# Transformer block with sparse and stick-breaking attention, FFN, then two layers

A Trainium2 kernel in Tile, and a series of changes to it. Each change is traced through the code, then its result is given.

The kernel streams weight tiles through a list of `Step`s: each tile is loaded by DMA, split into high and low `F32R` parts, and multiplied on TensorE against split activations into two rotating `mm` PSUM tiles. Evacuations on ScalarE and VectorE fill named SBUF tags and spawn side jobs such as `dsa_head`, `sb_head` and rope. `Side` runs these generators on three lanes, each with its own PSUM tags `a` and `b` and its own scratch tags, and advances every lane by one yield at a time. A job may wait for groups named in `after`, and `drain` or `ada_until` advances the lanes until given work is finished. The modulation blocks of `w_ada` are paid for by credits and computed on TensorE, or on VectorE through the accumulators `x0` and `k4`; data dependencies and slot reuse are tracked per tile.

## The inputs

The reference program's inputs, by name, type and shape:

~~~text
x: float32 [1, 256, 2048]
c: float32 [1, 2048]
positions: int32 [1, 256]
w_ada: float32 [1, 2048, 12288]
b_ada: float32 [1, 12288]
norm1_g: float32 [1, 2048]
w_in: float32 [1, 2048, 5456]
sb_norm_g: float32 [1, 1024]
dsa_norm_g: float32 [1, 1024]
w_out: float32 [1, 2048, 2048]
norm2_g: float32 [1, 2048]
w_up: float32 [1, 2048, 11008]
conv_w: float32 [1, 3, 11008]
conv_b: float32 [1, 11008]
w_down: float32 [1, 5504, 2048]
final_norm_g: float32 [2048]
norm_g_2: float32 [2, 2048]
w_in_2: float32 [2, 2048, 6726]
b_forget_2: float32 [2, 6]
mla_q_norm_g_2: float32 [2, 512]
w_uq_2: float32 [2, 512, 1152]
mla_kv_norm_g_2: float32 [2, 256]
w_ukv_2: float32 [2, 256, 1536]
lambda_q1_2: float32 [2, 64]
lambda_k1_2: float32 [2, 64]
lambda_q2_2: float32 [2, 64]
lambda_k2_2: float32 [2, 64]
diff_subln_g_2: float32 [2, 128]
rel_bias_2: float32 [32, 4]
w_out_2: float32 [2, 2048, 2048]
final_norm_g_2: float32 [2048]
~~~

## The kernel

This version passes the check below. Parts that the changes do not touch are left out, as marked.

~~~python
import math
from collections import deque
import numpy as np
import concourse.bass as bass
import concourse.tile as tile
from concourse import mybir
from concourse._compat import with_exitstack
F32 = mybir.dt.float32
F32R = mybir.dt.float32r
I32 = mybir.dt.int32
AF = mybir.ActivationFunctionType
ALU = mybir.AluOpType
AX = mybir.AxisListType
D = 2048
T = 256
P = 128
KD = D // P
D_FF = 5504
NFF = D_FF // P
FF_CHUNKS = ((0, 15), (15, 14), (29, 14))
TOPK = 64
NIN1 = 5456
EPS = 1e-6
NEG = -1e30
MARK = -3e38
BIG = 3e38
A_H, B_H, C_H = 6, 6, 4
IN_SIZES = (768, 768, 768, 6, 768, 512, 256, 64, 768, 512, 512, 512, 512)
IN_OFF = [0]
for _n in IN_SIZES:
    IN_OFF.append(IN_OFF[-1] + _n)
(O_AQ, O_AK, O_AV, O_AF, O_AG, O_CQ, O_CKV, O_KR, O_BG, O_DQ, O_DK, O_DV, O_DG, NIN2) = IN_OFF
TWO_PI = 2.0 * math.pi
LN_SET = "natural_log_exp_and_others"
CST = {}
CFG = {"p1": 72, "eng": "PPDDPPPPPPPP"}
def _t5_bucket(rel):
    n = np.abs(rel)
    base = np.where(rel > 0, 16, 0)
    edges = (8, 12, 16, 23, 32, 46, 64, 91)
    large = 7 + sum((n >= e).astype(np.int64) for e in edges)
    return base + np.where(n < 8, n, large)
def _constants():
    cols = []
    def put(name, a):
        full = np.zeros((P, a.shape[1]), np.float32)
        full[: a.shape[0]] = a
        CST[name] = (sum(c.shape[1] for c in cols), a.shape[1])
        cols.append(full)
    i = np.arange(P)
    put("ident", np.eye(P, dtype=np.float32))
    put("ntri", np.where(i[:, None] >= i[None, :], -1.0, 0.0))
    put("st01", (i[:, None] < i[None, :]).astype(np.float32))
# ... lines 54 to 56 left out
    def swap(width, rot):
        m = np.zeros((P, P), np.float32)
        for b in range(0, P, width):
            for j in range(rot):
                m[b + (j + rot // 2) % rot, b + j] = 1.0
        return m
# ... lines 63 to 87 left out
class Lane:
    def __init__(self, psum, pool, n):
        self.psum, self.pool, self.n = psum, pool, n
    def ps(self, which, shape):
        return self.psum.tile(shape, F32, tag=f"l{self.n}{which}", name=f"l{self.n}{which}")
    def sb(self, tag, shape, dt=F32):
        return self.pool.tile(shape, dt, tag=f"l{self.n}_{tag}", name=f"l{self.n}_{tag}")
class Side:
    def __init__(self, lanes):
        self.lanes = lanes
        self.run = [None] * len(lanes)
        self.wait = deque()
        self.open = {}
    def spawn(self, group, fn, after=()):
        self.open[group] = self.open.get(group, 0) + 1
        if group == "ada":
            self.wait.appendleft((group, fn, after))
        else:
            self.wait.append((group, fn, after))
    def fill(self):
        for n, lane in enumerate(self.lanes):
            if self.run[n] is None:
                for j, (group, fn, after) in enumerate(self.wait):
                    if not any(self.open.get(a, 0) for a in after):
                        del self.wait[j]
                        self.run[n] = (group, fn(lane))
                        break
    def advance(self):
        self.fill()
        for n in range(len(self.lanes)):
            if self.run[n] is not None:
                group, gen = self.run[n]
                try:
                    next(gen)
                except StopIteration:
                    self.run[n] = None
                    self.open[group] -= 1
    def drain(self, *groups):
        while any(self.open.get(g, 0) for g in groups):
            self.advance()
    def drain_all(self):
        while any(r is not None for r in self.run) or self.wait:
            self.advance()
class Step:
    __slots__ = ("loads", "kc", "n", "mm", "post", "pre", "ada")
    def __init__(self, loads, kc, n, mm, post=None, pre=None):
        self.loads, self.kc, self.n, self.mm, self.post, self.pre, self.ada = loads, kc, n, mm, post, pre, 0
@with_exitstack
def kernel_body(ctx, tc, I, cst, out, tap=None):
    nc = tc.nc
    PE, ACT, DVE = nc.tensor, nc.scalar, nc.vector
    tap = tap or (lambda name, ap: None)
    cp = ctx.enter_context(tc.tile_pool(name="cp", bufs=1))
    sp = ctx.enter_context(tc.tile_pool(name="sp", bufs=1))
    wp = ctx.enter_context(tc.tile_pool(name="wp", bufs=1))
    lp = ctx.enter_context(tc.tile_pool(name="lp", bufs=1))
    dp = ctx.enter_context(tc.tile_pool(name="dp", bufs=1, space=bass.MemoryType.DRAM))
    pp = ctx.enter_context(tc.tile_pool(name="pp", bufs=1, space=bass.MemoryType.PSUM))
    ctx.enter_context(tc.manual_schedule())
    side = Side([Lane(pp, lp, n) for n in range(3)])
    XT = cp.tile([P, KD, T], F32, name="XT")
    def slot(tag, name):
        return sp.tile([P, 2, T], F32, tag=tag if isinstance(tag, str) else f"s{tag}", name=name)
    class Act:
        def __init__(self, letter, first=0, shift=0):
            self.letter, self.first, self.shift, self.t = letter, first, shift, {}
        def pair(self, i):
            if i not in self.t:
                n = i - self.first + self.shift
                self.t[i] = tuple(sp.tile([P, 2, T], F32R, tag=f"{self.letter}{n}{x}", name=f"{self.letter}{n}{x}") for x in "hl")
            return self.t[i]
        def H(self, k):
            return self.pair(k // 2)[0][:, k % 2, :]
        def L(self, k):
            return self.pair(k // 2)[1][:, k % 2, :]
    def b2(t, n=2):
        return t.unsqueeze(1).broadcast_to([t.shape[0], n, t.shape[1]])
    def ring(name, shape=(P, 2, T)):
        return lp.tile(list(shape), F32, tag="w", bufs=3, name=name)
    def const(name, tag=None, rows=P, eng=nc.gpsimd):
        o, n = CST[name]
        t = cp.tile([P, n], F32, tag=tag or f"c_{name}", name=f"c_{name}")
        eng.dma_start(t[:rows], cst[:rows, o : o + n])
        return t
# ... lines 172 to 175 left out
    ones = cp.tile([P, P], F32, name="ones")
    DVE.memset(ones, 1.0)
    kcol = cp.tile([P, 4], F32, name="kcol")
    DVE.memset(kcol[:, 0:1], 1.0)
    DVE.memset(kcol[:, 1:2], math.pi / 2)
    ONE, HALFPI = kcol[:, 0:1], kcol[:, 1:2]
    def split(dst, src, scale=None):
        h, l = dst
        ACT.activation(h, src, AF.Copy) if scale is None else ACT.activation(h, src, AF.Identity, scale=scale)
        if scale is None:
            DVE.tensor_tensor(l, src, h.bitcast(F32), ALU.subtract)
        else:
            DVE.scalar_tensor_tensor(l, src, scale, h.bitcast(F32), op0=ALU.mult, op1=ALU.subtract)
    def rsqrt(L, dst, ms, n, pre=None, w=T):
        er = L.sb("t1" if w == T else "rs1", [P, 2, w])
        e, r = er[:, 0], er[:, 1]
# ... lines 192 to 202 left out
    GROUPS = []
    pcol = {}
    def rows(*items):
        GROUPS.append(items)
# ... lines 207 to 215 left out
    NPC = sum(it[2] for g in GROUPS for it in g)
    PC = cp.tile([P, NPC], F32, name="PC")
    def flat(ap, n):
        return bass.AP(tensor=ap.tensor, offset=ap.offset, ap=[[P, n], [1, P]])
    base = 0
    rowt = []
    for gi, g in enumerate(GROUPS):
# ... lines 223 to 225 left out
        for name, ap, n in g:
            nc.gpsimd.dma_start(rt[r : r + n], flat(ap, n))
            pcol[name] = base + r
            r += n
        rowt.append((rt, nrow, base))
        base += nrow
    def col(name, j, n=1):
        o = pcol[name] + j
        return PC[:, o : o + n]
    XTOK = I["x"][0].rearrange("(tt p) f -> p tt f", p=P)
    xs = []
    for j in range(8):
        t = slot(f"a{j // 2}{'hl'[j % 2]}", "xs")
        nc.scalar.dma_start(t, XTOK[:, :, j * T : (j + 1) * T])
        xs.append(t)
    posi = sp.tile([P, T], I32, tag="m3l", name="posi")
    nc.gpsimd.dma_start(posi, bass.AP(tensor=I["positions"].tensor, offset=I["positions"].offset, ap=[[0, P], [1, T]]))
    MOD = cp.tile([P, 96], F32, name="MOD")
    csil = cp.tile([P, KD], F32, name="csil")
    csil32 = cp.tile([P, KD, 32], F32, name="csil32")
    cps = pp.tile([P, KD], F32, tag="l2a", name="cps")
    DVE.memset(csil32, 0.0)
    PE.transpose(cps, crow[:16, 0, :P], ident[:16, :16])
    ACT.activation(csil, cps, AF.Silu)
    DVE.tensor_copy(csil32[:, :, 0], csil)
    def param_columns():
        for q in range(3):
            ps = pp.tile([P, 512], F32, tag=f"l2{'ab'[q % 2]}", name="pst")
            at = 0
            lo = 2 * q
            for rt, nrow, b in rowt[lo : lo + 2]:
                PE.transpose(ps[:, at : at + nrow], rt[:nrow], ident[:nrow, :nrow])
                at += nrow
            DVE.tensor_copy(PC[:, rowt[lo][2] : rowt[lo][2] + at], ps[:, :at])
            yield
    ada_plan = deque(zip((0, 2, 1, 3, 4, 5, 6, 7, 8, 9, 10, 11), CFG["eng"]))
    ada = {"k": 0, "credit": 0, "acc": None, "n": 0, "busy": False, "pend": 0}
    ada_done = set()
    def ada_raw(b, k):
        raw = wp.tile([P, 1024], F32, tag="raw", bufs=RAW, name="ada")
        nc.sync.dma_start(raw, I["w_ada"][0, k * P : (k + 1) * P, b * 1024 : (b + 1) * 1024])
        return raw
    def ada_cols(L, b, acc):
# ... lines 269 to 275 left out
            o = b * 8 + q * 4
            DVE.tensor_tensor(MOD[:, o : o + 4], ps[:, :, 0], col("b_ada", o, 4), ALU.add)
        ada_done.add(b)
        ada["pend"] -= 1
        yield
    def ada_on_dve(b):
        k, raw = ada["k"], ada_raw(b, ada["k"])
        if k == 0:
            ada["n"] += 1
            ada["pend"] += 1
            even = ada["n"] % 2
            ada["acc"] = (sp if even else cp).tile([P, 1024], F32, tag="x0" if even else "k4", name="acc")
            DVE.tensor_scalar(ada["acc"], raw, csil[:, 0:1], None, op0=ALU.mult)
        else:
            DVE.scalar_tensor_tensor(ada["acc"], raw, csil[:, k : k + 1], ada["acc"], op0=ALU.mult, op1=ALU.add)
        ada["k"] += 1
        if ada["k"] == KD:
            ada["k"] = 0
            side.spawn("ada", lambda L, acc=ada["acc"]: ada_cols(L, b, acc))
            ada_plan.popleft()
    def ada_on_pe(L, b):
        acc = L.ps("a", [P, T])
        k = 0
        while k < KD:
            while ada["credit"] <= 0:
                yield
            ada["credit"] -= 1
            raw = ada_raw(b, k)
            for q in range(4):
                PE.matmul(acc[32 * q : 32 * q + 32, :], csil32[:, k, :], raw[:, q * T : (q + 1) * T], start=k == 0, stop=k == KD - 1,
                          tile_position=(0, 32 * q))
            k += 1
        ada_plan.popleft()
        ada["busy"] = False
        yield
        sb = L.sb("t1", [P, T])
        ACT.copy(sb, acc)
        yield
        ps = L.ps("b", [P, 2, P])
        for j in range(2):
            PE.transpose(ps[:, j, :], sb[:, j * P : (j + 1) * P], ident)
        yield
        o = b * 8
        src = ps.rearrange("p j (q r) -> p q j r", r=32)[:, :, :, 0]
        DVE.tensor_tensor(MOD[:, o : o + 8].rearrange("p (q j) -> p q j", j=2), src, col("b_ada", o, 8).rearrange("p (q j) -> p q j", j=2), ALU.add)
        ada_done.add(b)
        yield
    def ada_tick(n):
        ada["credit"] += n
        while ada["credit"] > 0 and ada_plan and not ada["busy"]:
            b, engine = ada_plan[0]
            if engine == "D" and ada["k"] == 0 and ada["pend"] == 2:
                break
            if engine == "P":
                ada["busy"] = True
                side.spawn("ada", lambda L: ada_on_pe(L, b))
            else:
                ada["credit"] -= 1
                ada_on_dve(b)
    def ada_until(*blocks):
        while any(b not in ada_done for b in blocks):
            if ada["credit"] <= 0 and any(b in blocks for b, _ in ada_plan):
                ada_tick(2)
            else:
                ada_tick(0)
            side.advance()
    RAW = 5
    def mod(part, m):
        return MOD[:, part * 16 + m : part * 16 + m + 1]
    steps = []
    def mm_feature(ps, act, ks, n, first, last):
        blocks = [(m, min(P, n - m * P)) for m in range((n + P - 1) // P)]
        def go(wh, wl):
            for j, k in enumerate(ks):
                for m, w in blocks:
                    wsl = slice(m * P, m * P + w)
                    o = ps[0][:w, m, :]
                    for x, (a, b) in enumerate(((wh, act.H(k)), (wh, act.L(k)), (wl, act.H(k)))):
                        PE.matmul(o, a[:, j, wsl], b, start=first and j == 0 and m == 0 and x == 0,
                                  stop=last and j == len(ks) - 1 and x == 2, skip_group_check=True)
        return go
    def mm_token(ps, act, ks, n, first, last, seed=None):
        def go(wh, wl):
            if first and seed:
                seed()
            for j, k in enumerate(ks):
                for tt in range(2):
                    tsl = slice(tt * P, (tt + 1) * P)
                    for x, (a, b) in enumerate(((act.H(k), wh), (act.L(k), wh), (act.H(k), wl))):
                        PE.matmul(ps[0][:, tt, :n], a[:, tsl], b[:, j, :n],
                                  start=first and not seed and j == 0 and tt == 0 and x == 0,
                                  stop=last and j == len(ks) - 1 and x == 2, skip_group_check=True)
        return go
    def unit(loads, n, ks, act, evac, token=False, pre=None, kc=4, seed=None, koff=0, pre_at=0):
        ps = [None]
        pieces = [ks[i : i + kc] for i in range(0, len(ks), kc)]
        for i, pk in enumerate(pieces):
            first, last = i == 0, i == len(pieces) - 1
            ld = [(o, w, ap[(pk[0] - koff) * P : (pk[-1] + 1 - koff) * P].rearrange("(k p) n -> p k n", p=P)) for o, w, ap in loads]
            if token:
                core = mm_token(ps, act, pk, n, first, last, seed=(lambda s=seed: s(ps)) if seed else None)
            else:
                core = mm_feature(ps, act, pk, n, first, last)
            def mm(wh, wl, first=first, core=core):
                if first:
                    ps[0] = pp.tile([P, 2, T], F32, tag="mm", bufs=2, name="mm")
                core(wh, wl)
            steps.append(Step(ld, len(pk), n, mm, (lambda: evac(ps[0])) if last else None, pre if i == pre_at else None))
    def mat(ap, c0, n):
        return [(0, n, ap[:, c0 : c0 + n])]
    HALF = (Act("m", 0, 4), Act("a", 0, 0))
    MIX, H2 = Act("m"), Act("a")
    RS1 = cp.tile([P, T], F32, tag="RSa", name="RS1")
    a1 = cp.tile([P, KD], F32, name="a1")
    acc = cp.tile([P, 2, T], F32, tag="sq1", name="sqacc")
    def start_x():
        for j in range(8):
            ps = pp.tile([P, 2, T], F32, tag=f"l2{'ab'[j % 2]}", name="xt")
            for f in range(2):
                for tt in range(2):
                    PE.transpose(ps[:, f, tt * P : (tt + 1) * P], xs[j][:, tt, f * P : (f + 1) * P], ident)
            ACT.copy(XT[:, 2 * j : 2 * j + 2, :], ps)
            sq = ring("sq")
# ... lines 399 to 404 left out
    def ms_ps(L, acc):
        ps = L.ps("b", [P, T])
        PE.matmul(ps, ones, acc[:, 0, :], start=True, stop=False)
        PE.matmul(ps, ones, acc[:, 1, :], start=False, stop=True)
        return ps
    COS1, SIN1 = slot("m1l", "cos1"), slot("m2l", "sin1")
# ... lines 411 to 431 left out
    def h_tile(act, k, RS, a, sh):
        t = ring("ht", (P, T))
        DVE.scalar_tensor_tensor(t, XT[:, k, :], a[:, k : k + 1], RS, op0=ALU.mult, op1=ALU.mult)
        b = mod(sh, k)
        ACT.activation(act.H(k), t, AF.Identity, bias=b)
        DVE.scalar_tensor_tensor(act.L(k), t, b, act.H(k).bitcast(F32), op0=ALU.add, op1=ALU.subtract)
    def acol(dst, lo, n, part, gname):
        DVE.scalar_tensor_tensor(dst[:, lo : lo + n], MOD[:, part * 16 + lo : part * 16 + lo + n], 1.0, col(gname, lo, n), op0=ALU.add, op1=ALU.mult)
    perm1 = const("perm1", tag="k3")
    causal = const("causal")
    sbk = cp.tile([P, 512], F32, tag="k2", name="sbk")
# ... lines 443 to 445 left out
    PIX, PDS, DUPI, DUPX = (perm1[:, j * P : (j + 1) * P] for j in range(4))
    COSD, COSI, SIND, SINI = COS1[:, 0, :], COS1[:, 1, :], SIN1[:, 0, :], SIN1[:, 1, :]
# ... lines 448 to 475 left out
    S = {}
    W_IN = I["w_in"][0]
    def rope_tile(L, s, perm, R, cos, sin, nt=2):
        ps = L.ps("a", [P, 2, T])
        PE.matmul(ps[:R, :nt, :], perm[:R, :R], s[:R, :nt, :], start=True, stop=True)
        yield
        t = L.sb("t1", [P, 2, T])
        DVE.tensor_tensor(t[:R, :nt], ps[:R, :nt], b2(sin[:R], nt), ALU.mult)
        DVE.tensor_tensor(s[:R, :nt], s[:R, :nt], b2(cos[:R], nt), ALU.mult)
        DVE.tensor_tensor(s[:R, :nt], s[:R, :nt], t[:R, :nt], ALU.add)
        yield
# ... lines 487 to 496 left out
    kix = cp.tile([P, T], F32, tag="kdup", name="kix")
    wix = cp.tile([P, 2, 16], F32, name="wix")
    vds = cp.tile([P, 2, P], F32, tag="vds", name="vds")
    selm = cp.tile([P, 3, P], F32, tag="selm", name="selm")
    def small1(L):
        s = S["small"]
        yield from rope_dup(L, kix, s[:, 0, :], DUPI, DUPX, COSI, SINI)
# ... lines 504 to 551 left out
    QS = ((0, P), (P, 3 * P))
    def softmax(L, z, Pt, masks, scale, tag=""):
        mx = L.sb("mx" + tag, [P, 2])
        sm = L.sb("sm" + tag, [P, 2])
        for qt, (a, b) in enumerate(QS):
            DVE.tensor_tensor_reduce(Pt[:, a:b], z[:, a:b], masks[qt], -scale, BIG, ALU.add, ALU.min, mx[:, qt : qt + 1])
        for qt, (a, b) in enumerate(QS):
            ACT.activation(Pt[:, a:b], Pt[:, a:b], AF.Exp, bias=mx[:, qt : qt + 1], scale=-1.0, accum_out=sm[:, qt : qt + 1])
        rc = L.sb("rc" + tag, [P, 2])
        DVE.reciprocal(rc, sm)
        return rc
    def scores(z, pairs):
        for qt, (a, b) in enumerate(QS):
            for x, (q, k) in enumerate(pairs):
                PE.matmul(z[:, a:b], q[:, qt * P : (qt + 1) * P], k[:, : b - a], start=x == 0, stop=x == len(pairs) - 1)
    def pv(L, Pt, v):
        pt = L.ps("a", [P, 3, P])
        for j in range(3):
            PE.transpose(pt[:, j, :], Pt[:, j * P : (j + 1) * P], ident)
        PT = L.sb("t2", [P, 3, P])
        ACT.copy(PT, pt)
        yield
        o = L.ps("b", [P, T])
        PE.matmul(o[:, 0:P], v(0), PT[:, 0, :], start=True, stop=True)
        PE.matmul(o[:, P:T], v(0), PT[:, 1, :], start=True, stop=False)
        PE.matmul(o[:, P:T], v(1), PT[:, 2, :], start=False, stop=True)
        return o
    def merge(L, o, idx, g, acc, first):
        ACT.activation(MIX.H(idx), o, AF.Identity, scale=g)
        DVE.scalar_tensor_tensor(MIX.L(idx), o, g, MIX.H(idx).bitcast(F32), op0=ALU.mult, op1=ALU.subtract)
        sq = L.sb("t1", [P, 2, T])
        ACT.activation(sq[:, 0], o, AF.Square)
        if first:
            DVE.tensor_copy(acc, sq[:, 0])
        else:
            DVE.tensor_tensor(acc, acc, sq[:, 0], ALU.add)
    sqo = cp.tile([P, 2, T], F32, tag="sqq", name="sqo")
    sqd, sqs = sqo[:, 0], sqo[:, 1]
    RSd = cp.tile([P, T], F32, tag="RSb", name="RSd")
    RSs = cp.tile([P, T], F32, tag="RSc", name="RSs")
    done = {"d": 0, "s": 0}
    def rs_o(L, acc, dst):
        ps = L.ps("b", [P, T])
        PE.matmul(ps, ones, acc, start=True, stop=True)
        yield
        rsqrt(L, dst, ps, 1024)
        yield
    def dsa_head(L, h):
        z = L.ps("a", [P, 384])
        s = S[f"qds{h // 2}"]
        scores(z, [(s[:, h % 2, :], S["kvds"][:, 0, :])])
        Pt = L.sb("t3", [P, 384])
        sel = selm.rearrange("p a b -> p (a b)")
        rc = softmax(L, z, Pt, (sel[:, 0:P], sel[:, P:]), P**-0.5)
        for qt, (a, b) in enumerate(QS):
            DVE.tensor_scalar(Pt[:, a:b], Pt[:, a:b], rc[:, qt : qt + 1], None, op0=ALU.mult)
        yield
        yield
        o = yield from pv(L, Pt, lambda tt: vds[:, tt, :])
        merge(L, o, 8 + h, col("dsa_norm_g", h), sqd, done["d"] == 0)
        done["d"] += 1
        yield
    def sb_head(L, h):
        z = L.ps("a", [P, 384])
        q, k = S[f"qsb{h // 2}"][:, h % 2, :], S[f"ksb{h // 2}"][:, h % 2, :]
        v = S[f"vsb{h // 2}"]
        hs = slice((h % 2) * P, (h % 2 + 1) * P)
        PE.matmul(z[:, 0:T], k[:, 0:P], q, start=True, stop=False, skip_group_check=True)
        PE.matmul(z[:, T:384], k[:, P:T], q[:, P:T], start=False, stop=False, skip_group_check=True)
        for a in (0, T):
            PE.matmul(z[:, a : a + P], ident, STNEG, start=False, stop=False, skip_group_check=True)
        e = L.sb("t1", [P, 384])
        s = L.sb("t3", [P, 384])
        ACT.activation(e, z, AF.Abs)
        ACT.activation(e, e, AF.Exp, scale=-1.0)
        ACT.activation(e, e, AF.Ln, bias=ONE)
        DVE.scalar_tensor_tensor(s, z, 0.0, e, op0=ALU.max, op1=ALU.add)
        yield
        yield
        PE.matmul(z[:, 0:T], NTRI, s[:, 0:T], start=False, stop=False, skip_group_check=True)
        PE.matmul(z[:, P:T], NONE_, s[:, T:384], start=False, stop=False, skip_group_check=True)
        PE.matmul(z[:, T:384], NTRI, s[:, T:384], start=False, stop=True, skip_group_check=True)
        w = L.sb("t2", [P, 384])
        ACT.activation(w, z, AF.Exp)
        yield
        o = L.ps("b", [P, T])
        PE.matmul(o, v[:, 0, hs], w[:, 0:T], start=True, stop=False, skip_group_check=True)
        PE.matmul(o[:, P:T], v[:, 1, hs], w[:, T:384], start=False, stop=True, skip_group_check=True)
        merge(L, o, h, col("sb_norm_g", h), sqs, done["s"] == 0)
        done["s"] += 1
        yield
    def in_evac(name, i, p, scale=None, then=None):
        R = 80 if name == "small" else P
        nt = 1 if name == "small" else 2
        def ev(ps):
            if p == 0:
                S[name] = slot(i, name)
                ACT.activation(S[name][:R, :nt], ps[:R, :nt], AF.Copy, scale=1.0 if scale is None else scale)
            else:
                s = S[name][:R, :nt]
                if scale is None:
                    DVE.tensor_tensor(s, ps[:R, :nt], s, ALU.add)
                else:
                    DVE.scalar_tensor_tensor(s, ps[:R, :nt], scale, s, op0=ALU.mult, op1=ALU.add)
                if then:
                    then()
        return ev
    def rope_job(name, perm, R, cos, sin, group):
        return lambda: side.spawn(group, lambda L: rope_tile(L, S[name], perm, R, cos, sin))
    def h_half(L):
        acol(a1, 8, 8, 1, "norm1_g")
        yield
        for k in range(8, 16):
            h_tile(HALF[1], k, RS1, a1, 0)
            yield
    def after_qix():
        for qt in (1, 0):
            side.spawn("idx", lambda L, qt=qt: indexer(L, qt), after=("rix",))
    def after_qds():
        for h in range(8):
            side.spawn("dsa", lambda L, h=h: dsa_head(L, h), after=("rds", "idx"))
        side.spawn("rsd", lambda L: rs_o(L, sqd, RSd), after=("dsa",))
    def kvds_job():
        rope1 = lambda L: rope_tile(L, S["kvds"], PDS, 32, COSD, SIND, nt=1)
        side.spawn("rds", rope1)
        side.spawn("rds", vds_tok)
    def both(*fs):
        def go():
            for f in fs:
                f()
        return go
    for p in range(2):
        ks = list(range(8 * p, 8 * p + 8))
        def first_pre():
            side.drain("h1")
        def u(name, c0, n, i, scale=None, then=None, token=False, pre=None, p=p, ks=ks):
            unit(mat(W_IN, c0, n), n, ks, HALF[p], in_evac(name, i, p, scale, then), token=token, pre=pre)
        u("small", 5376, 80, "m0l", then=lambda: side.spawn("rix", small1), pre=first_pre if p else None)
        for j in range(4):
            then = rope_job(f"qix{j}", PIX, 80, COSI, SINI, "rix")
            u(f"qix{j}", 4352 + 256 * j, 256, f"m{j}h", then=both(then, after_qix) if j == 3 else then)
        u("kvds", 4096, 256, 0, then=kvds_job)
        for j in range(4):
            then = rope_job(f"qds{j}", PDS, 32, COSD, SIND, "rds")
            u(f"qds{j}", 3072 + 256 * j, 256, 1 + j, then=both(then, after_qds) if j == 3 else then)
        for j in range(4):
            u(f"ksb{j}", 1024 + 256 * j, 256, f"a{j}l")
            u(f"qsb{j}", 256 * j, 256, 5 + j, scale=P**-0.5)
            def heads(j=j):
                for h in (2 * j, 2 * j + 1):
                    side.spawn("sb", lambda L, h=h: sb_head(L, h), after=("rix", "rds", "idx"))
                if j == 3:
                    side.spawn("rss", lambda L: rs_o(L, sqs, RSs), after=("sb",))
            u(f"vsb{j}", 2048 + 256 * j, 256, f"a{j}h", then=heads, token=True)
    n_in = len(steps)
    sq1 = acc
    a2 = cp.tile([P, KD], F32, name="a2")
    def add_sq(acc, src, u, scale=None):
        sq = ring("sq")
        if scale is None:
            ACT.activation(sq, src, AF.Square)
        else:
# ... lines 714 to 720 left out
        def ev(ps):
            t = ring("wo")
            for j in range(2):
                m = 2 * u + j
                DVE.scalar_tensor_tensor(t[:, j], ps[:, j, :], mod(2, m), RS, op0=ALU.mult, op1=ALU.mult)
            x = XT[:, 2 * u : 2 * u + 2, :]
            DVE.tensor_tensor(x, x, t, ALU.add)
            if last:
                add_sq(sq1, x, u)
        return ev
    def norm2():
        flush()
        ada_until(6, 7, 8, 9)
        tap("x1", XT)
        L = side.lanes[0]
        RS2 = cp.tile([P, T], F32, tag="RSa", name="RS2")
        rsqrt(L, RS2, ms_ps(L, sq1), D)
        acol(a2, 0, 16, 4, "norm2_g")
        for k in range(KD):
            h_tile(H2, k, RS2, a2, 3)
    def wout_start(groups, half):
        if half:
            ada_until(4, 5)
        side.drain(*groups)
    W_OUT = I["w_out"][0]
    for half, RS in ((1, RSd), (0, RSs)):
        ks = list(range(8 * half, 8 * half + 8))
        groups = ("dsa", "rsd") if half else ("sb", "rss")
        for u_ in range(8):
            unit(mat(W_OUT, 256 * u_, 256), 256, ks, MIX, wout_evac(u_, RS, half == 0),
                 pre=(lambda g=groups, h=half: wout_start(g, h)) if u_ == 0 else None)
    n_wout = len(steps)
    W_UP, W_DOWN = I["w_up"][0], I["w_down"][0]
    def up_evac(act, pair, j):
        def ev(ps):
            def gen():
                y = ring("fy")
                for m in range(2):
                    c = pair + NFF * m
                    ACT.activation(y[:, m], ps[:, m, :], AF.Identity, bias=col("conv_b", c), scale=col("conv_w2", c))
                for m in range(2):
                    c = pair + NFF * m
                    DVE.scalar_tensor_tensor(y[:, m, 1:], ps[:, m, : T - 1], col("conv_w1", c), y[:, m, 1:], op0=ALU.mult, op1=ALU.add)
                    DVE.scalar_tensor_tensor(y[:, m, 2:], ps[:, m, : T - 2], col("conv_w0", c), y[:, m, 2:], op0=ALU.mult, op1=ALU.add)
                yield
                g = y[:, 0]
                ACT.activation(g, g, AF.Silu)
                DVE.tensor_tensor(g, g, y[:, 1], ALU.mult)
                split((act.H(j), act.L(j)), g)
                yield
            g = gen()
            next(g)
            soon.append(lambda: next(g))
        return ev
    fgn = cp.tile([P, KD], F32, name="fgn")
    sq2 = cp.tile([P, 2, T], F32, tag="sq2", name="sq2")
    def down_evac(nxt, u, last):
        def ev(ps):
            for j in range(2):
                m = 2 * u + j
                DVE.scalar_tensor_tensor(XT[:, m, :], ps[:, j, :], mod(5, m), XT[:, m, :], op0=ALU.mult, op1=ALU.add)
            if last:
                ms = [2 * u, 2 * u + 1]
                for m in ms:
                    split((nxt.H(m), nxt.L(m)), XT[:, m, :], scale=fgn[:, m : m + 1])
                x = XT[:, 2 * u : 2 * u + 2, :]
                add_sq(sq1, x, u)
                add_sq(sq2, x, u, scale=[col("final_norm_g", m) for m in ms])
        return ev
    XA = [Act("a"), Act("a")]
    for c, (f0, nf) in enumerate(FF_CHUNKS):
        GV = Act("m")
# ... lines 793 to 796 left out
        for u_ in range(8):
            pre = None
            if u_ == 0:
                def pre(c=c):
                    if c == 0:
                        ada_until(10, 11)
                    if c == 2:
                        DVE.tensor_tensor(fgn, col("final_norm_g", 0, 16), col("norm_g_2", 0, 16), ALU.mult)
# ... lines 805 to 807 left out
    rsx = cp.tile([P, 2], F32, name="rsx")
    rsk = cp.tile([P, 2], F32, name="rsk")
    G = {}
    def block2_consts():
        rp = cp.tile([P, 2 * T], F32, tag="k2", name="rope2")
        nc.gpsimd.dma_start(rp, cst[:, CST["rope2"][0] : CST["rope2"][0] + 2 * T])
        G["cosb"], G["sinb"] = rp[:, :T], rp[:, T:]
        pm = cp.tile([P, 4 * P], F32, tag="k3", name="perm2")
# ... lines 816 to 818 left out
        oh = sp.tile([P, 384], F32, tag="s0", name="oh")
        nc.gpsimd.dma_start(oh[:32], cst[:32, CST["onehot"][0] : CST["onehot"][0] + 384])
        rb = cp.tile([P, 4], F32, name="rb")
        nc.gpsimd.dma_start(rb[:32], I["rel_bias_2"])
        bf = cp.tile([P, 2], F32, name="bf")
        nc.gpsimd.dma_start(bf[64:70], I["b_forget_2"].rearrange("l h -> h l"))
        G["bf"] = bf
        lam = sp.tile([P, 8, 64], F32, tag="s1", name="lamin")
# ... lines 827 to 830 left out
    def t5_job(L):
# ... lines 832 to 834 left out
        d = cp.tile([P, 2, 2], F32, name="lamd")
# ... lines 836 to 841 left out
        dt = dp.tile([4, P, 384], F32, name="t5d")
# ... lines 843 to 850 left out
        t5 = cp.tile([P, 4, T], F32, tag="k4", name="t5")
# ... lines 852 to 865 left out
    def first_rs(L):
# ... lines 867 to 869 left out
        r1 = cp.tile([P, T], F32, tag="RSb", name="r1")
# ... lines 871 to 875 left out
        r2 = cp.tile([P, T], F32, tag="RSc", name="r2")
        RSX = G["rsx"] = cp.tile([P, T], F32, tag="RSa", name="RSX")
# ... lines 878 to 882 left out
    def second_x(L, r1):
# ... lines 884 to 888 left out
        e = cp.tile([P, 2, 2], F32, name="lame")
        ACT.activation(e, G["lamd"], AF.Exp)
        nl = cp.tile([P, 2], F32, name="lamv")
        gl = cp.tile([P, 2], F32, name="gl")
# ... lines 893 to 898 left out
    def layer_rs(L):
# ... lines 900 to 902 left out
        RSX = G["rsx"]
# ... lines 904 to 906 left out
    def layer(l):
        S2 = {}
        W = I["w_in_2"][l]
        WO = I["w_out_2"][l]
        WUQ = I["w_uq_2"][l]
        WUKV = I["w_ukv_2"][l]
        last = l == 1
        kd = list(range(KD))
        def need_rs():
            side.drain("rsx")
        def fm_evac(name, i, RS, scale=None, then=None, nt=2, R=P, need=False):
            def ev(ps):
                if need:
                    need_rs()
                s = S2[name] = i() if callable(i) else slot(i, name)
                rs = RS() if callable(RS) else RS
                if scale is None:
                    DVE.tensor_tensor(s[:R, :nt], ps[:R, :nt], b2(rs[:R], nt), ALU.mult)
                else:
                    DVE.scalar_tensor_tensor(s[:R, :nt], ps[:R, :nt], scale, b2(rs[:R], nt), op0=ALU.mult, op1=ALU.mult)
                if then:
                    then(s)
            return ev
        def tm_evac(name, i, rcol, then=None):
            def ev(ps):
                s = S2[name] = slot(i, name)
                for tt in range(2):
                    ACT.activation(s[:, tt], ps[:, tt, :], AF.Copy, scale=rcol[:, tt : tt + 1])
                if then:
                    then(s)
            return ev
        RSX = lambda: G["rsx"]
        def small2(s):
            S2["krd"] = cp.tile([P, T], F32, tag="kdup", name="krd")
            S2["cq"] = cp.tile([P, 2, 6], F32, tag="cq", name="cq")
            ncum = S2["ncum"] = cp.tile([P, T], F32, tag="vds", name="ncum")
            cq = S2["cq"]
            def kr(L):
                yield from rope_dup(L, S2["krd"], s[:, 0, :], G["dupi"], G["dupb"], G["cosb"], G["sinb"])
# ... lines 946 to 967 left out
        def normalise(Pt, rc):
            for qt, (a, b) in enumerate(QS):
                DVE.tensor_scalar(Pt[:, a:b], Pt[:, a:b], rc[:, qt : qt + 1], None, op0=ALU.mult)
        def fox(L, h):
# ... lines 972 to 978 left out
            M = L.sb("t2", [P, 384])
# ... lines 980 to 1043 left out
        H, CQ, M = XA[l], Act("m", 0, 5), Act("m")
        R = {}
# ... lines 1046 to 1053 left out
            def then_a(s, j=j):
                for h in (2 * j, 2 * j + 1):
                    side.spawn("fox", lambda L, h=h: fox(L, h), after=("sm2",))
# ... lines 1057 to 1062 left out
            def then_c(s, j=j):
                for h in (2 * j, 2 * j + 1):
                    side.spawn("diff", lambda L, h=h: diff(L, h), after=("x2",))
            unit(mat(W, O_DV + 256 * j, 256), 256, kd, H, tm_evac(f"dv{j}", f"m{3 + j}l", rsx, then=then_c), token=True)
        def lora(gname, u, nu):
            def then(s):
                def gen(L):
                    i0 = 2 * u + (2 if nu == 2 else 0)
                    for j in range(2):
                        split((CQ.H(i0 + j), CQ.L(i0 + j)), s[:, j, :], scale=col(gname, 2 * nu * l + 2 * u + j))
                    acc = R["acc", nu]
                    sq = L.sb("t1", [P, 2, T])
                    ACT.activation(sq, s, AF.Square)
                    if u == 0:
                        DVE.tensor_copy(acc, sq)
                    else:
                        DVE.tensor_tensor(acc, acc, sq, ALU.add)
                    yield
                    if u == nu - 1:
                        ps = ms_ps(L, acc)
                        yield
                        rsqrt(L, R["rs", nu], ps, 256 * nu)
                        yield
                        if nu == 1:
                            yield from rs_cols(L, R["rs", nu], rsk)
                side.spawn("lora", gen)
            return then
        def lora_start():
            side.drain("x2")
            side.open["kv"] = 1
            R["rs", 2] = cp.tile([P, T], F32, tag="RSb", name="RSQ")
            R["rs", 1] = cp.tile([P, T], F32, tag="RSc", name="RSK")
            R["acc", 2] = cp.tile([P, 2, T], F32, tag="sqq", name="sqq")
            R["acc", 1] = cp.tile([P, 2, T], F32, tag="sq2", name="sqk")
            R["x0"] = sp.tile([P, 4, T], F32, tag="x0", name="cq")
# ... lines 1098 to 1102 left out
        GATES = [(O_AG, "aq", 0, j) for j in range(3)] + [(O_BG, "qn", 6, j) for j in range(3)] + [(O_DG, "dq", 12, j) for j in range(2)]
        WHERE = (11, lambda: R["x1"][:, 0:2, :], lambda: R["x1"][:, 2:4, :], 10, 8, 9, 11, 10)
        def gate(i):
            off, oname, i0, j = GATES[i]
            def then(s):
                def gen(L):
                    sg = L.sb("t1", [P, 2, T])
                    ACT.activation(sg, s, AF.Silu)
                    DVE.tensor_tensor(sg, sg, S2[f"{oname}{j}"], ALU.mult)
                    yield
                    split(M.pair(i0 // 2 + j), sg)
                    yield
                side.spawn("gate", gen, after=("kv", "fox", "diff", "mla"))
            def pre():
                if i == 1:
                    side.drain("lora")
                    R["x1"] = sp.tile([P, 4, T], F32, tag="x0", name="gates")
# ... lines 1120 to 1125 left out
        def wait_lora():
            flush()
            side.drain("lora")
        def rs_of(nu):
            return lambda: R["rs", nu]
        uqv = WUQ.rearrange("r (h c) -> r h c", c=192)
        for j in range(3):
            unit([(0, P, uqv[:, 2 * j, :P]), (P, P, uqv[:, 2 * j + 1, :P])], 256, list(range(2, 6)), CQ,
                 fm_evac(f"qn{j}", 5 + j, rs_of(2)), pre=wait_lora if j == 0 else None, koff=2)
        def rope_b(name, nt=2):
            return lambda s: side.spawn("rb", lambda L: rope_tile(L, S2[name], G["pb"], P, G["cosb"], G["sinb"], nt=nt))
# ... lines 1137 to 1144 left out
            def then_b(s, j=j):
                for h in (2 * j, 2 * j + 1):
                    side.spawn("mla", lambda L, h=h: mla(L, h), after=("rb", "sm2"))
                if j == 2:
                    side.open["kv"] = 0
# ... lines 1150 to 1159 left out
        if not last:
            def wo_evac(u):
                def ev(ps):
                    x = XT[:, 2 * u : 2 * u + 2, :]
                    DVE.tensor_tensor(x, x, ps, ALU.add)
                    for m in (2 * u, 2 * u + 1):
                        split((XA[1].H(m), XA[1].L(m)), XT[:, m, :], scale=col("norm_g_2", 16 + m))
                    add_sq(sq1, x, u)
                return ev
            for u_ in range(8):
                unit(mat(WO, 256 * u_, 256), 256, kd, M, wo_evac(u_), pre=wait_gates if u_ == 0 else None)
        else:
            fin = {}
            ssq = cp.tile([P, 2, 8], F32, name="ssq")
# ... lines 1174 to 1181 left out
                def ev(ps):
                    y = fin["y", u] = slot(4 + u, f"y{u}")
                    j = ring("junk")
                    for tt in range(2):
                        ACT.activation(j[:, tt], ps[:, tt, :], AF.Square, accum_out=ssq[:, tt, u : u + 1])
                    DVE.tensor_tensor(y, ps, b2(fin[u // 2][:, u % 2, :]), ALU.mult)
                return ev
            def seed(u):
                def go(ps):
                    for tt in range(2):
                        for f in range(2):
                            PE.matmul(ps[0][:, tt, f * P : (f + 1) * P], XT[:, 2 * u + f, tt * P : (tt + 1) * P], ident,
                                      start=tt == 0 and f == 0, stop=False, skip_group_check=True)
                return go
            for u_ in range(8):
                unit(mat(WO, 256 * u_, 256), 256, kd, M, fin_evac(u_), token=True, pre=load_g if u_ == 0 else None, seed=seed(u_))
            def finish():
                L = side.lanes[0]
# ... lines 1200 to 1214 left out
    finish = layer(1)
    def spread(lo, hi, count):
        for x in range(count):
            steps[lo + x * (hi - lo) // count].ada += 1
    spread(0, n_in // 2 - 8, 32)
    spread(n_in // 2, n_in, CFG["p1"])
    spread(n_in, n_wout - 4, 96 - CFG["p1"])
    spread(n_wout + 4, n_wout + 50, 32)
    steps[n_wout + 62].pre = lambda: side.spawn("t5", t5_job)
    h1_at = n_in // 2 - 7
    deferred = []
    soon = []
    def flush():
        while soon or deferred:
            todo = soon[:] + deferred[:]
            soon.clear()
            deferred.clear()
            for f in todo:
                f()
    bufs = {}
    N = len(steps)
    def load(j):
        if 0 <= j < N:
            st = steps[j]
            w = wp.tile([P, 4, T], F32, tag="raw", bufs=RAW, name="raw")
            for o, n, ap in st.loads:
                nc.sync.dma_start(w[:, : st.kc, o : o + n], ap)
            wh = wp.tile([P, 4, T], F32R, tag="wh", bufs=4, name="wh")
            ACT.activation(wh[:, : st.kc, : st.n], w[:, : st.kc, : st.n], AF.Copy)
            bufs[j] = (w, wh)
    def low(j):
        if 0 <= j < N:
            st = steps[j]
            w, wh = bufs[j]
            wl = wp.tile([P, 4, T], F32R, tag="wl", bufs=3, name="wl")
# ... lines 1250 to 1252 left out
    for i in range(-3, min(N, stop)):
        if i == 0:
            ada_until(0, 2)
            acol(a1, 0, 8, 1, "norm1_g")
            first_half()
        if i >= 0:
            st = steps[i]
            if i == h1_at:
                ada_until(1, 3)
# ... lines 1262 to 1281 left out
_INS = [
# ... lines 1283 to 1287 left out
def kernel(**inputs):
# ... lines 1289 to 1292 left out
    for name in _INS:
        a = np.ascontiguousarray(inputs[name])
        arrays[f"in_{name}_dram"] = a
        aps[name] = nc.dram_tensor(f"in_{name}_dram", a.shape, mybir.dt.from_np(a.dtype), kind="ExternalInput").ap()
    cst = _constants()
    arrays["in_constants_dram"] = cst
    cst_ap = nc.dram_tensor("in_constants_dram", cst.shape, F32, kind="ExternalInput").ap()
    out = nc.dram_tensor("out_0_dram", (1, T, D), F32, kind="ExternalOutput").ap()
# ... lines 1301 to 1305 left out
~~~

## The check

Each version is built for the chip and then run in the instruction-level simulator with its race detector on. The run must end, and the outputs must be finite and agree with the reference within bounds. A version can fail by a data race (a PSUM bank conflict among them), a semaphore race, a deadlock, NaN or inf, wrong values, a read of memory that it has not written, or a refusal by the build. The simulator fills memory that was never written with NaN and refuses most reads of bytes that still belong to an earlier tile. Tile gives a tile its slot at its first write; tiles of one tag take their slots in the order in which the code first writes them, while other ready work may be reordered; a deadlock over slots is found when the kernel is built.

## Change 1, to the kernel above

~~~diff
--- before.py
+++ after.py
@@ -33,7 +33,7 @@
 TWO_PI = 2.0 * math.pi
 LN_SET = "natural_log_exp_and_others"
 CST = {}
-CFG = {"p1": 72, "eng": "PPDDPPPPPPPP"}
+CFG = {"p1": 70, "eng": "PPDDPPDDDDPP"}
 def _t5_bucket(rel):
     n = np.abs(rel)
     base = np.where(rel > 0, 16, 0)
@@ -568,6 +568,7 @@
         pt = L.ps("a", [P, 3, P])
         for j in range(3):
             PE.transpose(pt[:, j, :], Pt[:, j * P : (j + 1) * P], ident)
+        yield
         PT = L.sb("t2", [P, 3, P])
         ACT.copy(PT, pt)
         yield
@@ -575,6 +576,7 @@
         PE.matmul(o[:, 0:P], v(0), PT[:, 0, :], start=True, stop=True)
         PE.matmul(o[:, P:T], v(0), PT[:, 1, :], start=True, stop=False)
         PE.matmul(o[:, P:T], v(1), PT[:, 2, :], start=False, stop=True)
+        yield
         return o
     def merge(L, o, idx, g, acc, first):
         ACT.activation(MIX.H(idx), o, AF.Identity, scale=g)
@@ -600,12 +602,12 @@
         z = L.ps("a", [P, 384])
         s = S[f"qds{h // 2}"]
         scores(z, [(s[:, h % 2, :], S["kvds"][:, 0, :])])
+        yield
         Pt = L.sb("t3", [P, 384])
         sel = selm.rearrange("p a b -> p (a b)")
         rc = softmax(L, z, Pt, (sel[:, 0:P], sel[:, P:]), P**-0.5)
         for qt, (a, b) in enumerate(QS):
             DVE.tensor_scalar(Pt[:, a:b], Pt[:, a:b], rc[:, qt : qt + 1], None, op0=ALU.mult)
-        yield
         yield
         o = yield from pv(L, Pt, lambda tt: vds[:, tt, :])
         merge(L, o, 8 + h, col("dsa_norm_g", h), sqd, done["d"] == 0)
@@ -618,15 +620,15 @@
         hs = slice((h % 2) * P, (h % 2 + 1) * P)
         PE.matmul(z[:, 0:T], k[:, 0:P], q, start=True, stop=False, skip_group_check=True)
         PE.matmul(z[:, T:384], k[:, P:T], q[:, P:T], start=False, stop=False, skip_group_check=True)
-        for a in (0, T):
-            PE.matmul(z[:, a : a + P], ident, STNEG, start=False, stop=False, skip_group_check=True)
+        yield
         e = L.sb("t1", [P, 384])
         s = L.sb("t3", [P, 384])
         ACT.activation(e, z, AF.Abs)
         ACT.activation(e, e, AF.Exp, scale=-1.0)
         ACT.activation(e, e, AF.Ln, bias=ONE)
         DVE.scalar_tensor_tensor(s, z, 0.0, e, op0=ALU.max, op1=ALU.add)
-        yield
+        for a in (0, T):
+            DVE.tensor_tensor(s[:, a : a + P], s[:, a : a + P], ST01, ALU.mult)
         yield
         PE.matmul(z[:, 0:T], NTRI, s[:, 0:T], start=False, stop=False, skip_group_check=True)
         PE.matmul(z[:, P:T], NONE_, s[:, T:384], start=False, stop=False, skip_group_check=True)
@@ -637,6 +639,7 @@
         o = L.ps("b", [P, T])
         PE.matmul(o, v[:, 0, hs], w[:, 0:T], start=True, stop=False, skip_group_check=True)
         PE.matmul(o[:, P:T], v[:, 1, hs], w[:, T:384], start=False, stop=True, skip_group_check=True)
+        yield
         merge(L, o, h, col("sb_norm_g", h), sqs, done["s"] == 0)
         done["s"] += 1
         yield
~~~

The change moves four more `w_ada` blocks to the Vector engine, shifts yields in `pv`, `dsa_head` and `sb_head`, and replaces the `STNEG` matmuls by multiplying `s` with `ST01`. Two things are to be checked: whether masked entries of `w` are zero after `ACT.activation(w, z, AF.Exp)`, and whether `ada_cols` has read an `x0` or `k4` accumulator before a later block overwrites it.

In the kernel, `z` received `STNEG` through a matmul before anything read it, so `s` and `w` were both masked by it. Now `z` keeps the raw scores, and only the diagonal blocks of `s` are multiplied by `ST01`, which is 1 where key < query. The `NTRI` matmul gives key m of query q the value z[m, q] minus the sum of s[k, q] over k >= m. For an allowed key that sum contains its own softplus, so the exponent is never positive and `w` is at most 1. For a masked key, m >= q, every term of the sum is masked and 0. The exponent is then the bare score, which no line bounds: `w` is exp(z) where 0 is needed, and fp32 turns a score above about 88.7 into inf.

The accumulators alternate between `x0` and `k4`. The `pend` test stops a third block while two are open, and `appendleft` puts each reader at the head of the queue, so that place holds.

The fault lies at `ACT.activation(w, z, AF.Exp)`, which reads the lane's unmasked `z`. Smaller masked scores also bring later keys into `o`.

Verdict: it produces NaN or inf.

Result: the version produced NaN or inf.

~~~text
NonfiniteError: dt.float32@l0a_4212_set:[[384, 128], [1, 384]]_acted has 1 nonfinite elements, 0.002034505208333333%
~~~

## Change 2, to the kernel above

~~~diff
--- before.py
+++ after.py
@@ -33,7 +33,7 @@
 TWO_PI = 2.0 * math.pi
 LN_SET = "natural_log_exp_and_others"
 CST = {}
-CFG = {"p1": 72, "eng": "PPDDPPPPPPPP"}
+CFG = {"p1": 56, "eng": "PPDDPPPPPPPP", "split": 16}
 def _t5_bucket(rel):
     n = np.abs(rel)
     base = np.where(rel > 0, 16, 0)
@@ -385,6 +385,10 @@
         return [(0, n, ap[:, c0 : c0 + n])]
     HALF = (Act("m", 0, 4), Act("a", 0, 0))
     MIX, H2 = Act("m"), Act("a")
+    free = deque()
+    def mix_pair(i):
+        if i not in MIX.t:
+            MIX.t[i] = tuple(sp.tile([P, 2, T], F32R, tag=free.popleft(), name=f"mix{i}{x}") for x in "hl")
     RS1 = cp.tile([P, T], F32, tag="RSa", name="RS1")
     a1 = cp.tile([P, KD], F32, name="a1")
     acc = cp.tile([P, 2, T], F32, tag="sq1", name="sqacc")
@@ -577,6 +581,7 @@
         PE.matmul(o[:, P:T], v(1), PT[:, 2, :], start=False, stop=True)
         return o
     def merge(L, o, idx, g, acc, first):
+        mix_pair(idx // 2)
         ACT.activation(MIX.H(idx), o, AF.Identity, scale=g)
         DVE.scalar_tensor_tensor(MIX.L(idx), o, g, MIX.H(idx).bitcast(F32), op0=ALU.mult, op1=ALU.subtract)
         sq = L.sb("t1", [P, 2, T])
@@ -608,8 +613,13 @@
         yield
         yield
         o = yield from pv(L, Pt, lambda tt: vds[:, tt, :])
+        if done["d"] == 0:
+            free.extend([f"m{j}{x}" for j in range(4) for x in "hl"])
         merge(L, o, 8 + h, col("dsa_norm_g", h), sqd, done["d"] == 0)
         done["d"] += 1
+        done[h] = 1
+        if done.get(h ^ 1):
+            free.append(f"s{1 + h // 2}")
         yield
     def sb_head(L, h):
         z = L.ps("a", [P, 384])
@@ -639,12 +649,15 @@
         PE.matmul(o[:, P:T], v[:, 1, hs], w[:, T:384], start=False, stop=True, skip_group_check=True)
         merge(L, o, h, col("sb_norm_g", h), sqs, done["s"] == 0)
         done["s"] += 1
+        done[8 + h] = 1
+        if done.get(8 + (h ^ 1)):
+            free.extend([f"s{5 + h // 2}", f"a{h // 2}l", f"a{h // 2}h"])
         yield
     def in_evac(name, i, p, scale=None, then=None):
         R = 80 if name == "small" else P
         nt = 1 if name == "small" else 2
         def ev(ps):
-            if p == 0:
+            if p != 1:
                 S[name] = slot(i, name)
                 ACT.activation(S[name][:R, :nt], ps[:R, :nt], AF.Copy, scale=1.0 if scale is None else scale)
             else:
@@ -653,8 +666,8 @@
                     DVE.tensor_tensor(s, ps[:R, :nt], s, ALU.add)
                 else:
                     DVE.scalar_tensor_tensor(s, ps[:R, :nt], scale, s, op0=ALU.mult, op1=ALU.add)
-                if then:
-                    then()
+            if p != 0 and then:
+                then()
         return ev
     def rope_job(name, perm, R, cos, sin, group):
         return lambda: side.spawn(group, lambda L: rope_tile(L, S[name], perm, R, cos, sin))
@@ -680,29 +693,40 @@
             for f in fs:
                 f()
         return go
-    for p in range(2):
-        ks = list(range(8 * p, 8 * p + 8))
-        def first_pre():
-            side.drain("h1")
-        def u(name, c0, n, i, scale=None, then=None, token=False, pre=None, p=p, ks=ks):
-            unit(mat(W_IN, c0, n), n, ks, HALF[p], in_evac(name, i, p, scale, then), token=token, pre=pre)
-        u("small", 5376, 80, "m0l", then=lambda: side.spawn("rix", small1), pre=first_pre if p else None)
-        for j in range(4):
-            then = rope_job(f"qix{j}", PIX, 80, COSI, SINI, "rix")
-            u(f"qix{j}", 4352 + 256 * j, 256, f"m{j}h", then=both(then, after_qix) if j == 3 else then)
-        u("kvds", 4096, 256, 0, then=kvds_job)
-        for j in range(4):
-            then = rope_job(f"qds{j}", PDS, 32, COSD, SIND, "rds")
-            u(f"qds{j}", 3072 + 256 * j, 256, 1 + j, then=both(then, after_qds) if j == 3 else then)
-        for j in range(4):
-            u(f"ksb{j}", 1024 + 256 * j, 256, f"a{j}l")
-            u(f"qsb{j}", 256 * j, 256, 5 + j, scale=P**-0.5)
-            def heads(j=j):
-                for h in (2 * j, 2 * j + 1):
-                    side.spawn("sb", lambda L, h=h: sb_head(L, h), after=("rix", "rds", "idx"))
-                if j == 3:
-                    side.spawn("rss", lambda L: rs_o(L, sqs, RSs), after=("sb",))
-            u(f"vsb{j}", 2048 + 256 * j, 256, f"a{j}h", then=heads, token=True)
+    class Whole:
+        H = staticmethod(lambda k: HALF[k // 8].H(k))
+        L = staticmethod(lambda k: HALF[k // 8].L(k))
+    units = []
+    def u(*args, **kw):
+        units.append((args, kw))
+    u("small", 5376, 80, "m0l", then=lambda: side.spawn("rix", small1))
+    for j in range(4):
+        then = rope_job(f"qix{j}", PIX, 80, COSI, SINI, "rix")
+        u(f"qix{j}", 4352 + 256 * j, 256, f"m{j}h", then=both(then, after_qix) if j == 3 else then)
+    u("kvds", 4096, 256, 0, then=kvds_job)
+    for j in range(4):
+        then = rope_job(f"qds{j}", PDS, 32, COSD, SIND, "rds")
+        u(f"qds{j}", 3072 + 256 * j, 256, 1 + j, then=both(then, after_qds) if j == 3 else then)
+    for j in range(4):
+        u(f"ksb{j}", 1024 + 256 * j, 256, f"a{j}l")
+        u(f"qsb{j}", 256 * j, 256, 5 + j, scale=P**-0.5)
+        def heads(j=j):
+            for h in (2 * j, 2 * j + 1):
+                side.spawn("sb", lambda L, h=h: sb_head(L, h), after=("rix", "rds", "idx"))
+            if j == 3:
+                side.spawn("rss", lambda L: rs_o(L, sqs, RSs), after=("sb",))
+        u(f"vsb{j}", 2048 + 256 * j, 256, f"a{j}h", then=heads, token=True)
+    def in_unit(p, name, c0, n, i, scale=None, then=None, token=False, pre=None):
+        ks = list(range(KD)) if p is None else list(range(8 * p, 8 * p + 8))
+        unit(mat(W_IN, c0, n), n, ks, Whole if p is None else HALF[p], in_evac(name, i, p, scale, then), token=token, pre=pre)
+    NSPLIT = CFG["split"]
+    for args, kw in units[:NSPLIT]:
+        in_unit(0, *args, **kw)
+    n_half = len(steps)
+    for n, (args, kw) in enumerate(units[:NSPLIT]):
+        in_unit(1, *args, **kw, pre=None if n else lambda: side.drain("h1"))
+    for args, kw in units[NSPLIT:]:
+        in_unit(None, *args, **kw)
     n_in = len(steps)
     sq1 = acc
     a2 = cp.tile([P, KD], F32, name="a2")
@@ -1216,12 +1240,12 @@
     def spread(lo, hi, count):
         for x in range(count):
             steps[lo + x * (hi - lo) // count].ada += 1
-    spread(0, n_in // 2 - 8, 32)
-    spread(n_in // 2, n_in, CFG["p1"])
+    spread(0, n_half - 8, 32)
+    spread(n_half, n_in, CFG["p1"])
     spread(n_in, n_wout - 4, 96 - CFG["p1"])
     spread(n_wout + 4, n_wout + 50, 32)
     steps[n_wout + 62].pre = lambda: side.spawn("t5", t5_job)
-    h1_at = n_in // 2 - 7
+    h1_at = n_half - 7
     deferred = []
     soon = []
     def flush():
~~~

The change splits only the first 16 input units by halves, runs the rest over all of K through `Whole`, and gives `MIX` pairs tags taken from `free`. Two things are to be checked: whether each `free.popleft()` finds a tag whose earlier tile has had its last read, and whether both `HALF` operands stay intact until the last `Whole` unit has read them.

`free` receives the eight tags `m0h` to `m3l` just before the first `dsa` merge. They held `small`, the `qix` tiles, the rope tables and the positions. A `dsa` head starts only with no `rds` or `idx` job open, and `idx` waited for `rix`, so those reads are behind it. Later tags arrive when both heads sharing a tile are done: `s1` to `s4` from `qds`, then three tags per pair of `sb` heads.

Heads enter lanes in queue order, and both kinds take five `next` calls, so they leave in that order. When `sb` head 0 starts, `dsa` heads 0 to 5 are done: 8 + 3 tags against 10 wanted. Head 2 finds 12 against 12, head 4 finds 15 against 14, head 6 finds 18 against 16. No `popleft` meets an empty queue or a tile still to be read.

`HALF[0]` occupies `m4` to `m7` and `HALF[1]` `a4` to `a7`; `free` only ever holds `m0` to `m3`, `s1` to `s8` and `a0` to `a3`. `H2` reuses the `a` tags in `norm2`, which reads the `sq1` filled by `w_out`, after every `Whole` unit.

Verdict: it passes the check.

Result: the version passed the check.

## Change 3, to the kernel above

~~~diff
--- before.py
+++ after.py
@@ -618,21 +618,25 @@
         hs = slice((h % 2) * P, (h % 2 + 1) * P)
         PE.matmul(z[:, 0:T], k[:, 0:P], q, start=True, stop=False, skip_group_check=True)
         PE.matmul(z[:, T:384], k[:, P:T], q[:, P:T], start=False, stop=False, skip_group_check=True)
-        for a in (0, T):
-            PE.matmul(z[:, a : a + P], ident, STNEG, start=False, stop=False, skip_group_check=True)
+        yield
         e = L.sb("t1", [P, 384])
         s = L.sb("t3", [P, 384])
         ACT.activation(e, z, AF.Abs)
         ACT.activation(e, e, AF.Exp, scale=-1.0)
         ACT.activation(e, e, AF.Ln, bias=ONE)
         DVE.scalar_tensor_tensor(s, z, 0.0, e, op0=ALU.max, op1=ALU.add)
-        yield
+        for a in (0, T):
+            DVE.tensor_tensor(s[:, a : a + P], s[:, a : a + P], ST01, ALU.mult)
         yield
         PE.matmul(z[:, 0:T], NTRI, s[:, 0:T], start=False, stop=False, skip_group_check=True)
         PE.matmul(z[:, P:T], NONE_, s[:, T:384], start=False, stop=False, skip_group_check=True)
         PE.matmul(z[:, T:384], NTRI, s[:, T:384], start=False, stop=True, skip_group_check=True)
+        yield
         w = L.sb("t2", [P, 384])
-        ACT.activation(w, z, AF.Exp)
+        for a in (0, T):
+            DVE.tensor_tensor(w[:, a : a + P], z[:, a : a + P], STNEG, ALU.add)
+            ACT.activation(w[:, a : a + P], w[:, a : a + P], AF.Exp)
+        ACT.activation(w[:, P:T], z[:, P:T], AF.Exp)
         yield
         o = L.ps("b", [P, T])
         PE.matmul(o, v[:, 0, hs], w[:, 0:T], start=True, stop=False, skip_group_check=True)
~~~

The change removes the `STNEG` matmuls from `sb_head`, multiplies the diagonal blocks of `s` by `ST01`, adds `STNEG` to those of `w` before `Exp`, and moves yields. Two things are to be checked: whether `s` and `w` are zero at exactly the masked positions of both diagonal blocks, and whether the lane's `z`, `s` and `w` tiles stay valid across the yields.

The loop `for a in (0, T)` reaches columns 0 to 127 and 256 to 383, the two diagonal blocks. There `s` is max(z, 0) + ln(1 + exp(-|z|)), finite for a finite score, and `ST01` makes it 0 where key >= query. The `NTRI` and `NONE_` sums therefore count allowed keys only. `w` then takes `z` plus `STNEG`, the terms that the kernel summed in another order, so `Exp` gives the same zeros. Columns `P:T` pair keys 0 to 127 with queries 128 to 255, all allowed, and get `Exp` without a mask. The three ranges cover all 384 columns.

`z` spans 1536 bytes, one bank. The Trainium skill's page "PSUM — Partial Sum Buffer" says that only TensorE changes the written bits, so the reads and yields between leave them set and the later `start=False` matmuls add. A lane keeps one generator until `StopIteration`, and its tags carry the lane number. Within `sb_head`, `a`, `t3` and `t2` each hold one tile, so `z`, `s` and `w` last until their final read.

Verdict: it passes the check.

Result: the version passed the check.

## Change 4, on top of change 3

~~~diff
--- before.py
+++ after.py
@@ -33,7 +33,7 @@
 TWO_PI = 2.0 * math.pi
 LN_SET = "natural_log_exp_and_others"
 CST = {}
-CFG = {"p1": 72, "eng": "PPDDPPPPPPPP"}
+CFG = {"p1": 70, "eng": "PPDDPPDDDDPP"}
 def _t5_bucket(rel):
     n = np.abs(rel)
     base = np.where(rel > 0, 16, 0)
@@ -568,6 +568,7 @@
         pt = L.ps("a", [P, 3, P])
         for j in range(3):
             PE.transpose(pt[:, j, :], Pt[:, j * P : (j + 1) * P], ident)
+        yield
         PT = L.sb("t2", [P, 3, P])
         ACT.copy(PT, pt)
         yield
@@ -606,7 +607,6 @@
         for qt, (a, b) in enumerate(QS):
             DVE.tensor_scalar(Pt[:, a:b], Pt[:, a:b], rc[:, qt : qt + 1], None, op0=ALU.mult)
         yield
-        yield
         o = yield from pv(L, Pt, lambda tt: vds[:, tt, :])
         merge(L, o, 8 + h, col("dsa_norm_g", h), sqd, done["d"] == 0)
         done["d"] += 1
@@ -641,6 +641,7 @@
         o = L.ps("b", [P, T])
         PE.matmul(o, v[:, 0, hs], w[:, 0:T], start=True, stop=False, skip_group_check=True)
         PE.matmul(o[:, P:T], v[:, 1, hs], w[:, T:384], start=False, stop=True, skip_group_check=True)
+        yield
         merge(L, o, h, col("sb_norm_g", h), sqs, done["s"] == 0)
         done["s"] += 1
         yield
~~~

The change moves blocks 6 to 9 to the Vector engine, sets `p1` to 70, and shifts yields in `pv`, `dsa_head` and `sb_head`. Two things are to be checked: whether the lane's `pt` and `o` tiles stay valid across the new yields, and whether the `pend` limit ensures that `ada_cols` has read an `x0` or `k4` accumulator before that tag is written again.

`run[n]` holds one generator until `StopIteration`, and the tags that it takes through `L.ps` and `L.sb` carry the lane number. In `pv`, `pt` takes the `a` slot after `softmax` has read `z` for the last time; between the transposes and `ACT.copy(PT, pt)` there is now only a yield, during which other lanes write their own tags. `o` sits in `b`, and `merge` reads it before the same job ends. Both tiles stay valid, and the dropped yield in `dsa_head` ordered no data.

The VectorE blocks are 1, 3, 6, 7, 8 and 9, alternating `x0` and `k4`. `ada_until(1, 3)` at step 37 ends the first two before the credits from step 44 pay for blocks 4, 5 and then 6. `pend` rises at a block's first product and falls at the end of `ada_cols`. Block 8 wants the slot of 6. While the jobs of 6 and 7 are both open, `pend` is 2 and `ada_tick` breaks. The job of 6 is spawned to the head of `wait` with nothing in `after`, sixteen products before that of 7. A step pays for at most two products and a head leaves its lane after at most seven `next` calls, so the job of 6 is served first. `ada_until` still calls `side.advance()` after a break, so the open jobs end and block 8 proceeds.

Verdict: it passes the check.

Result: the version passed the check.

## Change 5, on top of change 3

~~~diff
--- before.py
+++ after.py
@@ -568,6 +568,7 @@
         pt = L.ps("a", [P, 3, P])
         for j in range(3):
             PE.transpose(pt[:, j, :], Pt[:, j * P : (j + 1) * P], ident)
+        yield
         PT = L.sb("t2", [P, 3, P])
         ACT.copy(PT, pt)
         yield
@@ -575,6 +576,7 @@
         PE.matmul(o[:, 0:P], v(0), PT[:, 0, :], start=True, stop=True)
         PE.matmul(o[:, P:T], v(0), PT[:, 1, :], start=True, stop=False)
         PE.matmul(o[:, P:T], v(1), PT[:, 2, :], start=False, stop=True)
+        yield
         return o
     def merge(L, o, idx, g, acc, first):
         ACT.activation(MIX.H(idx), o, AF.Identity, scale=g)
@@ -600,12 +602,12 @@
         z = L.ps("a", [P, 384])
         s = S[f"qds{h // 2}"]
         scores(z, [(s[:, h % 2, :], S["kvds"][:, 0, :])])
+        yield
         Pt = L.sb("t3", [P, 384])
         sel = selm.rearrange("p a b -> p (a b)")
         rc = softmax(L, z, Pt, (sel[:, 0:P], sel[:, P:]), P**-0.5)
         for qt, (a, b) in enumerate(QS):
             DVE.tensor_scalar(Pt[:, a:b], Pt[:, a:b], rc[:, qt : qt + 1], None, op0=ALU.mult)
-        yield
         yield
         o = yield from pv(L, Pt, lambda tt: vds[:, tt, :])
         merge(L, o, 8 + h, col("dsa_norm_g", h), sqd, done["d"] == 0)
@@ -641,6 +643,7 @@
         o = L.ps("b", [P, T])
         PE.matmul(o, v[:, 0, hs], w[:, 0:T], start=True, stop=False, skip_group_check=True)
         PE.matmul(o[:, P:T], v[:, 1, hs], w[:, T:384], start=False, stop=True, skip_group_check=True)
+        yield
         merge(L, o, h, col("sb_norm_g", h), sqs, done["s"] == 0)
         done["s"] += 1
         yield
~~~

The change adds yields after the transposes and the matmuls in `pv` and before `merge` in `sb_head`, and moves one in `dsa_head` ahead of `softmax`. Two things are to be checked: whether each lane's `z`, `pt` and `o` keep their slots until read after the yield, and whether `done` still lets exactly the first `merge` initialise `sqd` and `sqs`.

In `dsa_head`, `scores` fills `z` in the lane's `a` slot, and the job now yields before `softmax` reads it. `pt` in `pv` has the same tag, but its transposes are issued after `softmax`, so they follow the last read of `z`. `pt` then waits over a yield for `ACT.copy(PT, pt)`, and `o` in `b` waits over another for `merge`. A lane starts a new job only when `run[n]` is `None`, after `StopIteration`, and the other two lanes use tags with other numbers. In `sb_head`, `o` is the only `b` tile and is likewise read before the job ends. So `z`, `pt` and `o` keep their slots until read.

The argument `done["d"] == 0` is evaluated at the call of `merge`, after the new yields. `merge` has no yield of its own, and `done["d"] += 1` follows it directly; the same holds for `done["s"]`. No other lane can run between test and increment. One head per group therefore issues `DVE.tensor_copy(acc, sq[:, 0])`, and the seven others issue the add after it, in whichever order they come.

Verdict: it passes the check.

Result: the version passed the check.
